# A change to a kernel

A Trainium2 kernel in raw Bass. Each change is traced through the code before it is run; then its result is given, and at the end why.

## The inputs

From the reference program:

~~~python
D_MODEL = 1024
BATCH = 1
SEQ = 512
DEPTH = 2
N_MIXERS = 2
EPS = 1e-6
NEG_INF = -1e30
HG_HEADS = 8
HG_DK = 128
HG_DV = D_MODEL // HG_HEADS
HG_CHUNK = 64
NSA_HEADS = 16
NSA_KV = 4
NSA_GROUP = NSA_HEADS // NSA_KV
NSA_HD = D_MODEL // NSA_HEADS
CMP_LEN = 32
CMP_STRIDE = 16
SEL_LEN = 64
SEL_TOPK = 16
WINDOW = 512
Q_BLOCK = 32
FORCED_SCORE = 1e4
D_FF = 2816
CONV_W = 3
DEPTH_2 = 1
D_MIX = D_MODEL
ATT_WIDTH = D_MIX // 2
POOL_WIDTH = D_MIX - ATT_WIDTH
HEAD_DIM = 64
N_HEADS = ATT_WIDTH // HEAD_DIM
IDX_HEADS = 4
IDX_DIM = 64
IDX_ROPE_DIM = 32
INDEX_TOPK = 256
POOL_WINDOWS = (2, 4, 8, 16)
N_POOL_GROUPS = len(POOL_WINDOWS)
POOL_CH = POOL_WIDTH // N_POOL_GROUPS
ROPE_THETA = 10000.0
NORM_EPS = 1e-6
Q_BLOCK_2 = 128
IN_SPLITS = (ATT_WIDTH, ATT_WIDTH, ATT_WIDTH, IDX_HEADS * IDX_DIM, IDX_DIM, IDX_HEADS, POOL_WIDTH)
IN_COLS = sum(IN_SPLITS)
_drawn_inputs = setup_inputs
def setup_inputs(seed=0):
    out = dict(first_inputs(seed))
    for name, value in second_inputs(seed + 1).items():
        if name != "x":
            out[name + "_2"] = value
    return out
def setup_inputs(seed=0):
    import zlib
    import numpy as np
    out = dict(_drawn_inputs(seed))
    spreads = {}
    factors = {'norm_mix': 4.153,
     'norm_ffn': 4.608,
     'hg_gnorm': 6.855,
     'nsa_cmp_pe': 4.018,
     'ffn_conv_b': 6.146,
     'ffn1_norm_2': 4.722,
     'mix_norm_2': 4.058,
     'q_norm_2': 8.0,
     'k_norm_2': 8.0,
     'ffn2_norm_2': 7.487,
     'pool_scale_2': 2.713}
    for name, (base, spread) in spreads.items():
        noise = np.random.default_rng([zlib.crc32(name.encode()), seed]).standard_normal(out[name].shape)
        drawn = base * np.exp(spread * noise) if base else spread * noise
        out[name] = __import__('jax').numpy.asarray(drawn.astype(out[name].dtype))
    for name, factor in factors.items():
        out[name] = (out[name] * factor).astype(out[name].dtype)
    return out
~~~

## The kernel

This version passes the check below. Parts that the changes do not touch are left out, as marked.

~~~python
import numpy as np
import concourse.bass as bass
import concourse.mybir as mybir
F32 = mybir.dt.float32
F32R = mybir.dt.float32r
I32 = mybir.dt.int32
ALU = mybir.AluOpType
ACT = mybir.ActivationFunctionType
AX = mybir.AxisListType
P = 128
S = 512
D = 1024
KD = D // P
TT = S // P
# ... lines 15 to 20 left out
FIRST = 5
UP_GROUPS = KF // 2
LN_EXP = 6
LINE = 256
def constants():
    p = np.arange(P)[:, None]
    cols, at = [], {}
    def put(name, a):
        a = np.asarray(a, np.float32).reshape(P, -1)
        at[name] = (sum(c.shape[1] for c in cols), a.shape[1])
# ... lines 31 to 34 left out
    for m in range(5):
        hs = 1 << m
        own = (p // (2 * hs) == f // (2 * hs)) & (p // hs % 2 == 0) & (f // hs % 2 == 1)
# ... lines 38 to 41 left out
    tok = (np.arange(TT)[None, :, None] * P + p[:, :, None])
# ... lines 43 to 45 left out
    for tag, half in (("", 32), ("_i", 16)):
# ... lines 47 to 58 left out
    def up(self, key, by=1):
        self.n += by
        assert (self.name, key) not in self.found, (self.name, key)
        self.found[self.name, key] = self.n
        return self.sem, by
    def more(self, key, by=16):
# ... lines 65 to 67 left out
    def at(self, key):
        if not self.table:
            return self.sem, 1
        return self.sem, self.table[self.name, key]
# ... lines 72 to 74 left out
    def wait_ge(self, sem, value):
        if self.passed.get(sem.name, 0) < value:
            self.e.wait_ge(sem, value)
            self.passed[sem.name] = value
# ... lines 79 to 99 left out
class Kernel:
# ... lines 101 to 125 left out
    def memory(self):
# ... lines 127 to 144 left out
        self.ps = nc.alloc_psum_tensor("ps", [P, 8, S], F32)
# ... lines 146 to 150 left out
        self.rows = sb("vec_rows", [P, 4, P], at=ar + 16384)
# ... lines 152 to 154 left out
        at = ar + 81920 + 5 * 512
# ... lines 156 to 163 left out
        self.nq = sb("nsa_q", [P, 16, S], F32R, at=ar)
        self.nk = sb("nsa_k", [P, 8, S], F32R, at=ar + 32768)
        self.nk_lo = sb("nsa_k_lo", [P, 8, S], F32R, at=self.m_at + 12288)
# ... lines 167 to 172 left out
        at = [self.m_at]
# ... lines 174 to 218 left out
        place = {n: ar + 45056 + 8192 * j for j, n in enumerate(("t1", "t2", "t3", "t4"))}
# ... lines 220 to 253 left out
        io, at, used = self.io, {}, [0] * 4
# ... lines 255 to 272 left out
        self.units, self.loads, self.load_at, self.slot, self.slot_before, self.raw_before = [], [], {}, [], [], []
# ... lines 274 to 276 left out
        def load(key, pieces, slot=None):
# ... lines 278 to 291 left out
        def one(pieces, width=512):
# ... lines 293 to 358 left out
    def moving(self, feature, kt):
        if feature.startswith("t"):
            return self.feat[feature][:, kt, 0, :], self.feat[feature][:, kt, 1, :]
        kt, tok = kt + 4 * (feature[1] == "2"), slice(256 * (feature[2] == "2"), 256 * (feature[2] == "2") + 256)
# ... lines 363 to 379 left out
MOD_BESIDE = [(0, 2, 0), (0, 3, 1), (0, 4, 2), (0, 5, 3), (1, 0, 0), (1, 1, 0), (1, 2, 1), (1, 3, 2), (1, 4, 3), (1, 5, 4)]
POOL_SQUARES = ("hg", "ffn_a", "nsa")
HALVES = (1, 0)
# ... lines 383 to 411 left out
OUT_PAIRS = {"hg": (0, 1, 2, 3), "nsa": (0, 1, 2, 3), "dsa": (2, 3, 0, 1)}
DSA_GROUPS = (("index", 1536, 324), ("k", 512, 512), ("q", 0, 512), ("u", 1860, 512), ("v", 1024, 512))
INDEX, KEYS, QUERIES, POOLED, VALUES = range(5)
# ... lines 415 to 436 left out
        key, slot, pieces = K.loads[n]
# ... lines 438 to 463 left out
    for half in halves_of("ffn_d"):
# ... lines 465 to 484 left out
    tensor_norm_rest(K, "nsa", 5)
# ... lines 486 to 515 left out
    for part in range(2):
# ... lines 517 to 521 left out
        ins = K.nc.tensor.matmul(K.ps[:, bank, n:n + 1], K.m_acc[:, slot, n * P:(n + 1) * P], K.ones[:, 0:1], start=True, stop=True)
# ... lines 523 to 525 left out
    for half in range(2):
        for slot in range(4):
# ... lines 528 to 533 left out
        ins = K.nc.tensor.transpose(K.ps[:, bank + n // 4, n % 4 * P:(n % 4 + 1) * P], K.mod_rows[:, n * P:(n + 1) * P], K.ident)
# ... lines 535 to 550 left out
        bank, total = (4 if tag == "ffn_c" else 0) + n, K.plain_sum[s]
        K.pe.wait_ge(*K["squares_by_vector"].at((s, 7)))
        K.pe.wait_ge(*K["x_new"].at((tag, norm_order(tag)[5])))
        ins = K.nc.tensor.matmul(K.ps[:, bank, :], K.ones, total[:, :], start=True, stop=True)
# ... lines 555 to 558 left out
def tensor_unit_products(K, tag, u, items, done=None, midway=None):
    n = 0
    for at, (out, lhsT, rhs, start, stop) in enumerate(items):
        if midway and 2 * at == len(items):
            midway()
        ins = K.nc.tensor.matmul(out, lhsT, rhs, start=start, stop=stop)
# ... lines 565 to 574 left out
def feature_items(K, u, banks, moving=None, count=KD, by_bank=False, first=0):
# ... lines 576 to 584 left out
def token_items(K, u, banks, width, by_bank=False, features=None, count=KD):
# ... lines 586 to 589 left out
    for kk, t in sorted(order, key=lambda o: o[1]) if by_bank else order:
        kt, w = 2 * u[1] + kk, slice(kk * 512, kk * 512 + width)
        out, tok = K.ps[:, banks[t], 0:width], slice(t * P, (t + 1) * P)
# ... lines 593 to 595 left out
def hid_items(K, u, n, banks, by_token, by_bank=False):
    items, pair = [], n % UP_GROUPS
    hi, lo, hid_hi, hid_lo = K.hi(u), K.lo(u), K.ring_hi[n % 2], K.ring_lo[n % 2]
    order = [(kk, t) for kk in range(2) for t in range(4)]
    for kk, t in sorted(order, key=lambda o: o[1]) if by_bank else order:
        out, opens, ends = K.ps[:, banks[t], :], pair == kk == 0, pair == UP_GROUPS - 1 and kk == 1
        if by_token:
            w, tok = slice(kk * 512, kk * 512 + 512), slice(t * P, (t + 1) * P)
# ... lines 604 to 610 left out
def tensor_first_unit(K, h_tag, u0, banks, width=None):
# ... lines 612 to 630 left out
def tensor_group(K, h_tag, u0, banks, width=None, beside=None, tag=None, midway=None, first=False):
# ... lines 632 to 640 left out
        at = (u0 + u, pairs[u])
# ... lines 642 to 672 left out
    at, banks, before = K.unit["hg", n, gi] + u, range(4, 8), beside_levels(i - 1) if i else ("q", 1, 3)
# ... lines 674 to 678 left out
        ins = K.nc.tensor.matmul(out, lhsT, rhs, start=start, stop=stop)
# ... lines 680 to 690 left out
def tensor_hgrn_mix(K):
    nc, pe = K.nc, K.pe
    def scores(m, h):
        n = level_number(m, h)
        q, _, k = hgrn_tiles(K, h)
        if m < 0:
            evac_wait(K, pe, ("hg", "q", n % 4))
            evac_wait(K, pe, ("hg", "q", h))
            pe.wait_ge(*K["small_vec"].at(("k", h)))
        else:
            pe.wait_ge(*K["hg_key"].at(made_with(h, max(m, 1))))
            if m:
                pe.wait_ge(*K["hg_query"].at(made_with(h, m)))
        if m == 6:
            pe.wait_ge(*placed(K, level_number(5, 4 + h) if h < 2 else n - 2))
        elif n >= 4:
            pe.wait_ge(*placed(K, n - 4))
        for c in range(TT):
            first, second = slice(c * P, c * P + 64), slice(c * P + 64, (c + 1) * P)
            if m == 6:
                ins = nc.tensor.matmul(K.ps[0:64, level_bank(m, h), second], k[:, first], q[:, second], start=True, stop=True)
            elif m == 5:
                s, t = c * P, c * P + 64
                nc.tensor.matmul(K.ps[0:32, level_bank(m, h), s + 32:s + 64], k[:, s:s + 32], q[:, s + 32:s + 64], start=True, stop=True)
                ins = nc.tensor.matmul(K.ps[64:96, level_bank(m, h), t + 32:t + 64], k[:, t:t + 32], q[:, t + 32:t + 64], start=True, stop=True)
            else:
                nc.tensor.matmul(K.ps[0:64, level_bank(m, h), first], k[:, first], q[:, first], start=True, stop=True)
                ins = nc.tensor.matmul(K.ps[64:P, level_bank(m, h), second], k[:, second], q[:, second], start=True, stop=True)
        ins.then_inc(*K["hg_scores"].up(n))
# ... lines 720 to 744 left out
    def output(h):
# ... lines 746 to 752 left out
        else:
            pe.wait_ge(*K["squared"].at(("head", h - 2)))
# ... lines 755 to 761 left out
    def square_sum(h):
        pe.wait_ge(*K["squared"].at(("head", h)))
# ... lines 764 to 782 left out
        for after, fn in ((2, turn), (3, carry), (5, square_sum), (4, output)):
# ... lines 784 to 789 left out
    two = slice(2 * p, 2 * p + 2)
# ... lines 791 to 794 left out
    tile, at = K.decay_at[m] if m else (K.proj[:, 8:16, :].rearrange("p h t -> p (h t)"), 0)
# ... lines 796 to 809 left out
def tensor_out_unit(K, tag, i, u):
    gi, pair = HALVES[i], OUT_PAIRS[tag][u]
    at = K.unit[tag + "_out", gi] + u
    K.pe.wait_ge(*K["h_low"].at((tag + "_out", 2 * pair + 1)))
# ... lines 814 to 816 left out
MOD_AMID = {"ffn_a": (1, 0), "ffn_b": (5, 4)}
MODS_IN_SECOND_HALF = {2: 2, 4: 3, 8: 4}
def tensor_ffn(K, tag):
    pe = K.pe
    before = PLAIN_BEFORE.get(tag)
# ... lines 822 to 838 left out
        tensor_group(K, tag, K.unit[tag, g], up_banks(tag, g), beside=beside if before and g == 0 else None,
                     first=g == 0 and not before)
    if tag in FAST:
        tensor_fast_up(K, tag, emptied)
    for h, half in enumerate(halves_of(tag)):
# ... lines 844 to 847 left out
        for pair in range(UP_GROUPS):
            u, final = K.unit[tag, "down"] + h * UP_GROUPS + pair, pair == UP_GROUPS - 1
            pe.wait_ge(*K["hid_low"].at((tag, h * UP_GROUPS + pair) if tag in FAST else (tag, pair, 1)))
# ... lines 851 to 865 left out
            if tag in MOD_AMID and h == 0 and pair == 8:
                part, slot = MOD_AMID[tag]
                emptied(UP_GROUPS - 1)
                pe.wait_ge(*K["mod_unit_added"].at((1, part, KD - 1)))
                tensor_mod_columns(K, (1, part), slot, 0)
            if tag == "ffn_a" and h and pair in MODS_IN_SECOND_HALF:
                part = MODS_IN_SECOND_HALF[pair]
                pe.wait_ge(*K["x_new"].at((tag, norm_order(tag)[3])))
                pe.wait_ge(*K["mod_unit_added"].at((1, part, KD - 1)))
                tensor_mod_columns(K, (1, part), part - 1, part + 3)
            if h and 1 <= pair < 5:
                if tag == "ffn_d":
                    tensor_store(K, pair - 1, halves_of(tag)[0])
# ... lines 879 to 881 left out
        before = PLAIN_BEFORE[tag]
# ... lines 883 to 888 left out
    before = {"ffn_a": "hg", "ffn_b": "nsa"}[tag]
# ... lines 890 to 900 left out
    pe, ps = K.pe, K.ps
    for g, product in fast_order():
        u, (_, feature, role) = K.unit[tag, g, product], PRODUCTS[product]
        bank, opens = fast_bank(tag, g, role), product in OPENING
# ... lines 905 to 971 left out
        if u < 2:
            hidden(u)
SLOTS = ((3,), (2, 0), (1,))
SLOT_OF = {3: 0, 2: 1, 0: 1, 1: 2}
IN_SLOT = {3: 0, 2: 0, 0: 384, 1: 0}
ROW_AT = {3: 0, 2: 512, 0: 896, 1: 1024}
KEY_AT = {0: 0, 1: 512, 3: 896, 2: 1024}
UNITS = 32
def unit_of(u):
# ... lines 981 to 986 stand in the diff
HEADS = 8
def dsa_kept(K, e, u, bank):
# ... lines 989 to 1004 stand in the diff
        if u:
            kept(u - 1, bank)
        for n, (t, k) in enumerate(tiles):
            at = ROW_AT[t] + k * P
            ins = nc.tensor.transpose(K.ps[:, bank, n * P:(n + 1) * P], K.n_p[u % 3][:, at:at + P], K.ident)
        ins.then_inc(*K["nsa_turned"].up((u, bank)))
    def kept(u, bank):
        pe.wait_ge(*K["nsa_kept_vec" if bank == 5 else "nsa_kept_act"].at((u, bank)))
    def values(v, tiles):
        p, br = v // 2, v % 2
        i = p // 2
        if br == 0 and tiles[0] == 0 and p:
            pe.wait_ge(*K["h_low"].at(("nsa_out", p - 1)))
        for k in tiles:
            kept(2 * v + 1, {0: 4, 1: 5, 3: 5, 2: 6}[k])
            w = (TT - k) * P
            for u in (2 * v, 2 * v + 1):
                ins = nc.tensor.matmul(K.ps[own_rows(u), OUT_BANK, k * P:S], K.nv[:, k, 64 * i + 256 * br:64 * i + 256 * br + 64],
                                       K.n_pT[u % 2][:, KEY_AT[k]:KEY_AT[k] + w], start=br == 0 and k == 0, stop=False)
# ... lines 1024 to 1036 left out
    def compressed_keys():
# ... lines 1038 to 1040 left out
        for rows in (slice(0, 64), slice(64, P)):
            ins = nc.tensor.matmul(K.ps[rows, 6, 0:128], K.w2[0:64, :], hs[0:64, :, :], start=True, stop=True)
# ... lines 1043 to 1047 left out
    def compressed(i, step):
        if step == 0:
# ... lines 1050 to 1052 left out
            for j in range(4):
                head, cols = 4 * i + j, slice(96 - 32 * j, 224 - 32 * j)
                nc.tensor.matmul(K.ps[:, 7, :], K.kc[:, i, cols], K.nq[:, head, :], start=j == 0, stop=False)
                ins = nc.tensor.matmul(K.ps[:, 7, :], K.kc_lo[:, i, cols], K.nq[:, head, :], start=False, stop=j == 3)
# ... lines 1057 to 1061 left out
            ins.then_inc(*K["c_scores"].up(i))
        elif step == 5:
            pe.wait_ge(*K["c_scaled"].at(i))
            for t in range(TT):
                ins = nc.tensor.transpose(K.ps[:, 7, t * P:(t + 1) * P], K.spc[:, t * P:(t + 1) * P], K.ident)
            ins.then_inc(*K["c_turned"].up(i))
    nsa_evac(K, pe, 2)
    nsa_evac(K, pe, 4)
    pe.wait_ge(*K["key_twice"].at((3, 1, 1)))
# ... lines 1071 to 1078 stand in the diff
            tensor_stay_busy(K, 4, 6)
            turn_gates()
        if n == UNITS + 2:
            tensor_out_unit(K, "nsa", 0, 0)
        if n == 0:
            compressed_keys()
        if v is not None:
            values(v, (0, 1, 3, 2))
            if v % 2:
# ... lines 1088 to 1105 left out
        tensor_out_unit(K, "nsa", 0, u)
    K.pe.wait_ge(*K["h_low"].at(("nsa_out", KD - 1)))
    for u in range(4):
        tensor_out_unit(K, "nsa", 1, u)
def dsa_evac(K, e, gi, n):
    e.wait_ge(*K["act_evac"].at(("dsa", gi, n)))
def tensor_dsa_in(K):
    nc, pe = K.nc, K.pe
    def index_heads():
        for n, (cols, rows) in enumerate(((slice(0, P), P), (slice(P, 2 * P), P), (slice(2 * P, 2 * P + 64), 64))):
            dsa_evac(K, pe, INDEX, n)
            pe.wait_ge(*K["rotated_v"].at("i"))
            for t in range(TT):
                ins = nc.tensor.transpose(K.ps[0:rows, n, t * P:(t + 1) * P], K.ti[:, t, cols], K.ident)
            ins.then_inc(*K["index_heads"].up(n))
    def index_scores(t):
# ... lines 1122 to 1125 left out
        for h in range(4):
            rows = own_rows(h)
            if t < 3:
                pe.wait_ge(*K["relu"].at((t + 1, h)))
            nc.tensor.matmul(K.ps[:, h, 0:w], K.iT[rows, h // 2, t * P:(t + 1) * P], K.iT[rows, 2, 0:w], start=True, stop=True) \
# ... lines 1131 to 1170 left out
def tensor_dsa_mix(K):
    nc, pe = K.nc, K.pe
    def scores(u, slot):
        rows, p = own_rows(u), u // 2
        if u:
            pe.wait_ge(*K["dsa_max"].at((u - 1, SLOTS[slot][-1])))
        else:
            dsa_evac(K, pe, VALUES, SCORE_BANKS[slot])
        for t in SLOTS[slot]:
            w, tok = (t + 1) * P, slice(t * P, (t + 1) * P)
            out = K.ps[:, score_bank(t), IN_SLOT[t]:IN_SLOT[t] + w]
            nc.tensor.matmul(out, K.dq_hi[rows, p, tok], K.dk_hi[rows, p, 0:w], start=True, stop=False)
            nc.tensor.matmul(out, K.dq_lo[rows, p, tok], K.dk_hi[rows, p, 0:w], start=False, stop=False)
            nc.tensor.matmul(out, K.dq_hi[rows, p, tok], K.dk_lo[rows, p, 0:w], start=False, stop=True) \
                .then_inc(*K["dsa_scores"].up((u, t)))
    def turn(u, bank):
        tiles = {4: [(t, 0) for t in range(4)], 5: [(1, 1), (2, 1), (3, 1), (3, 3)], 6: [(2, 2), (3, 2)]}[bank]
# ... lines 1188 to 1254 left out
        ins = K.nc.tensor.transpose(K.ps[:, n, j * P:(j + 1) * P], K.xT[:, half * 4 + j, t * P:(t + 1) * P], K.ident)
# ... lines 1256 to 1280 left out
    if fast is not None and fast[2] in ADDED:
        act.wait_ge(*K["pool_sum"].at((*fast[:2], PRODUCTS[fast[2]][0])))
    elif fast is not None and fast[2] in WEIGHTS_IN:
# ... lines 1284 to 1290 left out
def scalar_start(K):
    nc, act = K.nc, K.act
    nc.scalar.dma_start(K.const[:, :], K.io["const"]).then_inc(*K.first_rows_landed.more("all"))
    for tile, first, n, src in K.vec_at.values():
        if tile == 0:
            nc.scalar.dma_start(K.rows[first:first + n, tile, :], src).then_inc(*K.first_rows_landed.more("all"))
# ... lines 1297 to 1299 left out
    for kt in range(KD):
        act.wait_ge(*K["x_turned"].at(kt))
        nc.scalar.activation(K.xT[:, kt, :], K.ps[:, kt % 4, :], ACT.Copy).then_inc(*K["x_in"].up(kt))
# ... lines 1303 to 1323 left out
def scalar_rstd(K, tag):
    act, rstd = K.act, K.scratch[tag][2]
    act.wait_ge(*K["x_squares_summed"].at((tag, norm_order(tag)[-1])))
    K.nc.scalar.activation(rstd[:, :], K.ps[:, norm_bank(tag), :], ACT.Ln, bias=K.eps, scale=1.0 / D).then_inc(*K["rstd"].up((tag, "ln")))
    act.wait_ge(*K["rstd"].at((tag, "ln")))
    K.nc.scalar.activation(rstd[:, :], rstd[:, :], ACT.Exp, scale=-0.5).then_inc(*K["rstd"].up(tag))
def scalar_norm_apply(K, tag, h_tag, bias, need=None):
# ... lines 1331 to 1336 left out
        K.nc.scalar.activation(hi, t, ACT.Identity, bias=bias(kt)).then_inc(*K["h_high"].up((h_tag, kt)))
# ... lines 1338 to 1341 left out
def scalar_norm(K, tag, h_tag, bias, need=None):
# ... lines 1343 to 1353 left out
def scalar_plain_square(K, tag, n):
    kt = norm_order(tag)[n]
    K.act.wait_ge(*K["x_new"].at((tag, kt)))
    for s in PLAIN_SUMS[tag]:
# ... lines 1358 to 1361 left out
        K.nc.scalar.activation(K.plain_sq[s][n % 2][:, :], K.xT[:, kt, :], ACT.Square,
                               scale=K.v["final_norm"][:, kt:kt + 1] if s == "final" else 1.0).then_inc(*K["squared"].up((s, n)))
def scalar_plain_rstd(K, tag):
    nc, act, (s, *second) = K.nc, K.act, PLAIN_SUMS[tag]
    r, bank = (K.rstd_first if second else K.rstd_of[tag])[:, :], 4 if tag == "ffn_c" else 0
    scalar_ln_exp(K)
    act.wait_ge(*K["x_squares_summed"].at((s, "all")))
    ins = nc.scalar.activation(r, K.ps[:, bank, :], ACT.Ln, bias=K.eps, scale=1.0 / D)
    if tag == "ffn_c":
        ins = nc.scalar.activation(K.token_rstd, K.ps[:, bank + 1, 0:TT], ACT.Ln, bias=K.eps, scale=1.0 / D)
    ins.then_inc(*K["rstd"].up((tag, "ln")))
    act.wait_ge(*K["rstd"].at((tag, "ln")))
    ins = nc.scalar.activation(r, r, ACT.Exp, scale=-0.5)
    if tag == "ffn_c":
        ins = nc.scalar.activation(K.token_rstd, K.token_rstd, ACT.Exp, scale=-0.5)
    ins.then_inc(*K["rstd"].up(tag))
    if second:
        r = K.rstd_of[tag][:, :]
        act.wait_ge(*K["final_step"].at("squares"))
        nc.scalar.activation(r, r, ACT.Ln, bias=K.eps, scale=1.0 / D).then_inc(*K["rstd"].up(("final", "ln")))
        act.wait_ge(*K["rstd"].at(("final", "ln")))
        nc.scalar.activation(r, r, ACT.Exp, scale=-0.5).then_inc(*K["rstd"].up("final"))
def scalar_hgrn_in(K):
    nc, act = K.nc, K.act
    F, GT = KD, 3 * KD
    for i, n in enumerate("fq"):
        for gi in range(2):
# ... lines 1389 to 1394 left out
            for j in range(4):
                b, kt = 4 * gi + j, 4 * gi + j
                src = K.ps[:, b, :]
                if n == "f":
                    nc.scalar.activation(K.hg_kk[:, kt, :], src, ACT.Sigmoid, scale=-1.0).then_inc(*K["small_act"].up(("k", kt)))
# ... lines 1400 to 1406 left out
    for u in range(4):
        if u == 3:
            for j in (0, 2):
                summed_beside(K, act, "q", 1, j)
                nc.scalar.activation(K.proj[:, 4 + j, :], K.ps[:, 4 + j, :], ACT.Copy).then_inc(*K["act_evac"].up(("hg", "q", 4 + j)))
# ... lines 1412 to 1414 left out
def scalar_hgrn_mix(K):
    nc, act = K.nc, K.act
    def place(m, h):
        n, hs = level_number(m, h), 1 << m
        act.wait_ge(*K["hg_scores"].at(n))
        act.wait_ge(*placed(K, level_number(4, h)))
        for r in range(0, P, 2 * hs):
            rows, cols = slice(r, r + hs), slice(r + hs, r + 2 * hs)
            ins = nc.scalar.activation(chunks(K.hg_scT[:, h, :])[rows, :, cols], chunks(K.ps[:, level_bank(m, h), :])[rows, :, cols], ACT.Copy)
        ins.then_inc(*K["hg_placed_act"].up(n))
    def keep_turned(h):
# ... lines 1426 to 1428 left out
        nc.scalar.activation(K.hg_kdT[h % 2][:, :], K.ps[:, 4 + h % 2, :], ACT.Copy).then_inc(*K["hg_turned_kept"].up(h))
    def square(h):
        act.wait_ge(*K["hg_out"].at(h))
        nc.scalar.activation(hgrn_tiles(K, h)[2], K.ps[:, 2 + h % 2, :], ACT.Square).then_inc(*K["squared"].up(("head", h)))
    def rstd(h):
# ... lines 1434 to 1436 left out
        nc.scalar.activation(r, K.ps[:, 7, :], ACT.Ln, bias=K.eps, scale=1.0 / P).then_inc(*K["head_rstd"].up((h, "ln")))
        act.wait_ge(*K["head_rstd"].at((h, "ln")))
        nc.scalar.activation(r, r, ACT.Exp, scale=-0.5).then_inc(*K["head_rstd"].up(h))
    def high(h):
        act.wait_ge(*K["gated_g"].at(h))
        nc.scalar.activation(K.h_hi[:, h, :], hgrn_tiles(K, h)[0], ACT.Copy).then_inc(*K["h_high"].up(("hg_out", h)))
# ... lines 1443 to 1452 left out
        tiles = range(4) if n == "g" else (0, 2)
# ... lines 1454 to 1468 left out
        for after, fn in ((2, keep_turned), (5, rstd), (4, square), (6, high)):
# ... lines 1470 to 1503 left out
    K.nc.scalar.add_instruction(mybir.InstLoadActFuncSet(name=K.nc.get_next_instruction_name(), act_func_set_id=LN_EXP, ins=[], outs=[]))
# ... lines 1505 to 1508 left out
def scalar_features(K, tag, u):
    before = PLAIN_BEFORE.get(tag)
# ... lines 1511 to 1515 left out
    if u >= 4:
        name = ("t1", "t3", "t2", "t4")[u - 4]
        K.act.wait_ge(*K["feature_made"].at((tag, name)))
        K.nc.scalar.activation(K.feat[name][:, :, 0, :], K.feat_raw[name][:, :, 1, :], ACT.Copy).then_inc(*K["h_high"].up((tag, name)))
def scalar_fast_up(K, tag, conv):
# ... lines 1521 to 1527 left out
    def begin_conv(g):
# ... lines 1529 to 1532 left out
        for j in range(2):
            f = 2 * g + j
            nc.scalar.activation(K.gate_buf[:, j, :], K.gate_raw[:, j, :], ACT.Identity, bias=bias[:, f:f + 1], scale=wt[:, 2, f:f + 1]) \
            .then_inc(*K["act_evac"].up((tag, "conv", g, j)))
    for n, (g, product) in enumerate(order):
        if 0 < n < len(order) + SPL - 3:
            scalar_split(K, first + n + 3)
        if product == "p1":
# ... lines 1541 to 1543 left out
            nc.scalar.activation(K.u2[:, :, :], first_sum(g), ACT.Copy).then_inc(*K["first_copied"].up((tag, g)))
            if conv is not None and g > PLAIN_GROUPS:
                gate(g - 1)
        elif product == "p2" and conv is not None:
# ... lines 1548 to 1550 left out
            nc.scalar.activation(K.gate_raw[:, :, early], first_sum(g), ACT.Copy).then_inc(*K["act_evac"].up((tag, "gate", g)))
# ... lines 1552 to 1560 left out
def scalar_hid_high(K, tag, n):
    pair, act = n % UP_GROUPS, K.act
# ... lines 1563 to 1566 left out
    act.wait_ge(*K["hid_gated"].at((tag, pair, 1) if pair < PLAIN_GROUPS else (tag, pair)))
    K.nc.scalar.activation(K.ring_hi[n % 2][:, :, :], K.hid[:, 2 * pair:2 * pair + 2, :], ACT.Copy).then_inc(*K["hid_high"].up((tag, n)))
def scalar_ffn(K, tag, conv=False):
    nc, act = K.nc, K.act
    for g in range(PLAIN_GROUPS if tag in FAST else UP_GROUPS):
# ... lines 1572 to 1586 left out
        for j in range(0 if tag in FAST else 2):
            act.wait_ge(*K["hid_gated"].at((tag, g, j)))
            nc.scalar.activation(K.hid_hi[:, 2 * g + j, :], K.cb[j][:, :], ACT.Copy).then_inc(*K["hid_high"].up((tag, g, j)))
# ... lines 1590 to 1615 left out
def scalar_x_by_token(K, t, half):
# ... lines 1617 to 1619 left out
    K.nc.scalar.activation(K.out_tok[:, t, half * 512:(half + 1) * 512], K.ps[:, 4 + t, :], ACT.Copy).then_inc(*K["x_by_token_kept"].up(t))
def scalar_nsa_in(K):
    nc, act = K.nc, K.act
    def evac(gi, n):
        b = 4 * (gi % 2) + n
        act.wait_ge(*K["unit_multiplied"].at(K.unit["nsa", gi] + 3))
        if gi == 0:
            for half in range(2):
                ins = nc.scalar.activation(K.nc_kv[0:64, n // 2, n % 2 * 2 + half, :], K.ps[64 * half:64 * half + 64, b, :], ACT.Copy)
            ins.then_inc(*K["act_evac"].up(("nsa", gi, n)))
# ... lines 1630 to 1636 stand in the diff
                ins = nc.scalar.activation(K.nk[own, 2 * n + half, :], K.ps[own, b, :], ACT.Copy)
            ins.then_inc(*K["act_evac"].up(("nsa", gi, n)))
        elif n % 2 == 0:
            nc.scalar.activation(K.nv[:, n, :], K.ps[:, b, :], ACT.Copy).then_inc(*K["act_evac"].up(("nsa", gi, n)))
    for gi in range(6):
        u0 = K.unit["nsa", gi]
        if gi == 5:
            for n in range(4):
                evac(4, n)
        for u in range(4):
# ... lines 1647 to 1652 left out
def scalar_nsa_mix(K):
    nc, act = K.nc, K.act
    def weights(u, t):
        at, w = ROW_AT[t], (t + 1) * P
        sc, j = K.n_p[u % 3][:, at:at + w], u % 3
        act.wait_ge(*K["nsa_max"].at((u, t)))
        nc.scalar.activation(sc, sc, ACT.Exp, bias=K.n_mx[:, j, t:t + 1], scale=-1.0, accum_out=K.n_rs[:, j, t:t + 1]) \
            .then_inc(*K["nsa_exp"].up((u, t)))
    def keep_turned(u, bank):
        at, w = {4: (0, 512), 6: (1024, 256)}[bank]
# ... lines 1663 to 1665 left out
        nc.scalar.activation(K.n_pT[u % 2][:, at:at + w], K.ps[:, bank, 0:w], ACT.Copy).then_inc(*K["nsa_kept_act"].up((u, bank)))
    def high(p):
        act.wait_ge(*K["nsa_pair"].at(p))
        nc.scalar.activation(K.h_hi[:, p, :], K.ps[:, OUT_BANK, :], ACT.Copy).then_inc(*K["h_high"].up(("nsa_out", p)))
# ... lines 1670 to 1673 left out
    def compressed(i, step):
        if step == 0:
# ... lines 1676 to 1678 left out
            nc.scalar.activation(K.c_sT[:, :], K.ps[:, 7, :], ACT.Copy).then_inc(*K["c_kept"].up(i))
# ... lines 1680 to 1682 left out
        elif step == 5:
# ... lines 1684 to 1686 left out
            nc.scalar.activation(K.c_pT[:, :], K.ps[:, 7, :], ACT.Copy).then_inc(*K["c_probs"].up(i))
# ... lines 1688 to 1690 left out
    for n in range(UNITS + 4):
        if n >= 7 and n % 4 == 3:
            high((n - 7) // 4)
# ... lines 1694 to 1707 left out
        if n == 0:
            act.wait_ge(*K["c_value"].at(0))
            act.wait_ge(*K["c_zero"].at("keys"))
            nc.scalar.activation(K.kc[:, :, 96:128], K.ps[:, 6, 0:128].rearrange("p (a b) -> p a b", a=4), ACT.Copy) \
# ... lines 1712 to 1714 left out
def scalar_dsa_in(K):
    nc, act = K.nc, K.act
    def index_heads():
        act.wait_ge(*K["rotated_v"].at("i"))
        for n in range(2):
            act.wait_ge(*K["index_heads"].at(n))
            nc.scalar.activation(K.iT[:, n, :], K.ps[:, n, :], ACT.Copy).then_inc(*K["index_kept"].up(n))
        act.wait_ge(*K["index_heads"].at(2))
        nc.scalar.activation(K.iT[0:64, 2, :], K.ps[0:64, 2, :], ACT.Copy)
        nc.scalar.activation(K.iT[64:P, 2, :], K.ps[0:64, 2, :], ACT.Copy).then_inc(*K["index_kept"].up(2))
# ... lines 1725 to 1736 left out
    def head_rstd(name, n):
        ss = K.ss[:, n, :]
        act.wait_ge(*K["head_summed"].at(name))
        nc.scalar.activation(ss, ss, ACT.Ln, bias=K.eps, scale=1.0 / 64).then_inc(*K["head_rstd"].up(("dsa", name, "ln")))
        act.wait_ge(*K["head_rstd"].at(("dsa", name, "ln")))
        nc.scalar.activation(ss, ss, ACT.Exp, scale=-0.5).then_inc(*K["head_rstd"].up(("dsa", name)))
    def heads_high(name, dst, base, scale):
        for p in range(4):
            act.wait_ge(*K["heads_turned"].at((name, p)))
            nc.scalar.activation(dst[:, p, :], K.ps[:, base + p, :], ACT.Copy, scale=scale).then_inc(*K["heads_high"].up((name, p)))
    def evac(gi, n):
# ... lines 1748 to 1756 left out
        nc.scalar.activation(dst[:, n, :], K.ps[:, 4 * (gi % 2) + n, 0:width], ACT.Copy,
                             scale=1.0 if gi == POOLED else K.token_rstd[:, n:n + 1]).then_inc(*K["act_evac"].up(("dsa", gi, n)))
# ... lines 1759 to 1788 left out
def scalar_dsa_mix(K):
    nc, act = K.nc, K.act
    def weights(u, t):
        at, w = ROW_AT[t], (t + 1) * P
# ... lines 1793 to 1796 left out
    def keep_turned(u, bank):
        at, w = {4: (0, 512), 6: (1024, 256)}[bank]
# ... lines 1799 to 1801 left out
        nc.scalar.activation(K.d_pT[u % 2][:, at:at + w], K.ps[:, bank, 0:w], ACT.Copy).then_inc(*K["dsa_kept_act"].up((u, bank)))
    def high(v):
        act.wait_ge(*K["dsa_out"].at(v))
        nc.scalar.activation(K.h_hi[:, v, :], K.ps[:, OUT_BANK, :], ACT.Copy).then_inc(*K["h_high"].up(("dsa_out", v)))
    def pool_mean(n):
        d = K.pool_buf[n % 2][:, n, :]
        act.wait_ge(*K["pool_corrected"].at(n))
        nc.scalar.activation(d, d, ACT.Copy, scale=1.0 / (2 << n)).then_inc(*K["pool_mean"].up(n))
# ... lines 1810 to 1862 left out
def vector_mod_unit(K, m):
    dve, (layer, part, slot), kt = K.dve, MOD_BESIDE[m // KD], m % KD
# ... lines 1865 to 1867 left out
        ins = K.nc.vector.tensor_scalar(acc, raw, c, None, ALU.mult)
    else:
        dve.wait_ge(*K["mod_unit_added"].at((layer, part, kt - 1)))
        ins = K.nc.vector.scalar_tensor_tensor(acc, raw, c, acc, ALU.mult, ALU.add)
    ins.then_inc(*K["mod_unit_added"].up((layer, part, kt)))
def vector_mod_add(K, layer, part, bank):
    K.dve.wait_ge(*K["mod_summed"].at((layer, part)))
    K.nc.vector.tensor_tensor(K.mod[:, layer, part, :], K.ps[:, bank, 0:KD], K.mod_b[:, layer, part, :], ALU.add) \
        .then_inc(*K["mod_ready"].up(f"mod{layer}{part}"))
# ... lines 1877 to 1882 left out
def vector_scales(K, layer, part, gain):
    dst = K.mod[:, layer, part, :]
    K.dve.wait_ge(*K["mod_ready"].at(f"mod{layer}{part}"))
    K.nc.vector.scalar_tensor_tensor(dst, dst, 1.0, K.v[gain][:, layer * KD:(layer + 1) * KD], ALU.add, ALU.mult) \
        .then_inc(*K["mod_ready"].up(f"ms{layer}{part}"))
def vector_start(K):
# ... lines 1889 to 1902 left out
    nc.vector.tensor_tensor(e1, l1, mx, ALU.subtract).then_inc(*K["small_vec"].up("lb_less"))
    dve.wait_ge(*K["small_act"].at("c"))
    for u in range(2 * KD):
        part, kt, slot = u // KD, u % KD, u % FIRST
# ... lines 1907 to 1930 left out
def vector_norm_apply(K, tag, h_tag, scale, bias, need=None):
# ... lines 1932 to 1936 left out
    def low(kt):
        t, hi, lo = nt[kt % 4][:, :], K.h_hi[:, kt, :].bitcast(F32), K.h_lo[:, kt, :]
        dve.wait_ge(*K["h_high"].at((h_tag, kt)))
        nc.vector.scalar_tensor_tensor(lo, t, bias(kt), hi, ALU.add, ALU.subtract).then_inc(*K["h_low"].up((h_tag, kt)))
# ... lines 1941 to 2031 left out
def vector_hgrn_mix(K):
# ... lines 2033 to 2036 left out
        n, (_, _, _, scT, ps) = level_number(-1, 2 * p + 1), hgrn_pair(K, p)
# ... lines 2038 to 2040 left out
    def place(m, p):
        n, hs, (_, _, _, scT, ps) = level_number(m, 2 * p + 1), 1 << m, hgrn_pair(K, p)
        blocks = P // (2 * hs)
        own = lambda ap: ap.rearrange("p (c n a t) -> p c n a t", c=2 * TT, a=2, t=hs)[:, :, :, 1, :]
        mask = halves(K.c2[f"level{m}"].bitcast(I32), hs)[:, :, 1, :].unsqueeze(1).broadcast_to([P, 2 * TT, blocks, hs])
        dve.wait_ge(*K["hg_scores"].at(n))
        dve.wait_ge(*K["hg_placed"].at(n - KD))
        nc.vector.copy_predicated(own(scT), mask, own(ps)).then_inc(*K["hg_placed"].up(n))
# ... lines 2049 to 2109 left out
    def low(h):
# ... lines 2111 to 2148 left out
        for after, fn in ((3, states), (5, normed), (6, low)):
# ... lines 2150 to 2172 left out
def vector_out_proj(K, tag, gain, beside=None):
# ... lines 2174 to 2202 left out
def vector_features(K, tag, u):
# ... lines 2204 to 2208 left out
    def made(name, a, b):
        nc.vector.tensor_tensor(K.feat_raw[name][:, :, 1, :], a, b, ALU.subtract).then_inc(*K["feature_made"].up((tag, name)))
    def low(name):
# ... lines 2212 to 2229 left out
def vector_fast_up(K, tag, conv):
    nc, dve, first, before = K.nc, K.dve, K.unit[tag, PLAIN_GROUPS, "p5"], PLAIN_BEFORE.get(tag)
    gate_buf, gate_raw, u2 = K.gate_buf, K.gate_raw, K.u2[:, :, :]
    early, late = slice(0, 256), slice(256, 512)
    part = lambda g, name: K["up_part"].at((tag, g, name))
    made = lambda g, name: K["up_part"].up((tag, g, name))
    two = lambda g: K.hid[:, 2 * g:2 * g + 2, :]
# ... lines 2237 to 2247 left out
    def gated(g):
        dve.wait_ge(*K["silu"].at((tag, g)))
        dve.wait_ge(*(part(g, "up0") if before is None else part(g, "scaled")))
        nc.vector.tensor_tensor(two(g), two(g), gate_buf[:, :, :], ALU.mult).then_inc(*K["hid_gated"].up((tag, g)))
    order = fast_order()
    for n, (g, product) in enumerate(order):
# ... lines 2254 to 2264 left out
        if product == "p6":
            dve.wait_ge(*K["first_copied"].at((tag, g)))
            nc.vector.tensor_tensor(u2, bank(g, "W"), u2, ALU.subtract).then_inc(*made(g, "u2"))
            dve.wait_ge(*part(g, "u2"))
            nc.vector.tensor_tensor(two(g)[:, :, late], u2, bank(g, "Z"), ALU.add).then_inc(*made(g, "u3"))
            dve.wait_ge(*part(g, "u3"))
            nc.vector.tensor_tensor(two(g)[:, :, late], two(g)[:, :, late], bank(g, "Y"), ALU.subtract).then_inc(*made(g, "up1"))
# ... lines 2272 to 2276 left out
        elif product == "p3":
            late_gate = gate_buf if conv is None else gate_raw
            nc.vector.tensor_tensor(late_gate[:, :, late], bank(g, "Y"), u2, ALU.subtract).then_inc(*made(g, "gate1"))
            if conv is None:
                dve.wait_ge(*part(g, "gate1"))
# ... lines 2282 to 2292 left out
def vector_hid_low(K, tag, n):
    pair, ring = n % UP_GROUPS, n % 2
# ... lines 2295 to 2297 left out
def vector_ffn(K, tag, gain, conv=None):
    nc, dve, cb = K.nc, K.dve, [K.cb_of(tag, j) for j in range(2)]
    before = PLAIN_BEFORE.get(tag)
    if conv is not None:
        wt, bias = K.v[f"conv_w{conv}"].rearrange("p (w k) -> p w k", w=3), K.v[f"conv_b{conv}"]
    for g in range(PLAIN_GROUPS if tag in FAST else UP_GROUPS):
# ... lines 2304 to 2348 left out
        for j in range(0 if tag in FAST else 2):
            hi = K.hid_hi[:, 2 * g + j, :]
            dve.wait_ge(*K["hid_high"].at((tag, g, j)))
            nc.vector.tensor_tensor(K.hid_lo[:, 2 * g + j, :], cb[j], hi.bitcast(F32), ALU.subtract) \
# ... lines 2353 to 2384 left out
def vector_nsa_in(K):
# ... lines 2386 to 2396 left out
    def evac(gi, n):
        b = 4 * (gi % 2) + n
        dve.wait_ge(*K["unit_multiplied"].at(K.unit["nsa", gi] + 3))
        if gi == 0:
            dve.wait_ge(*K["act_evac"].at(("nsa", gi, n)))
            for half in range(2):
                ins = nc.vector.tensor_copy(K.nc_kv[64:P, n // 2, n % 2 * 2 + half, 0:S - 1], K.ps[64 * half:64 * half + 64, b, 1:S])
            ins.then_inc(*K["dve_evac"].up(("nsa", gi, n)))
        elif gi < 3:
# ... lines 2406 to 2413 stand in the diff
            for half in range(2):
                own = own_rows(half)
                ins = nc.vector.tensor_tensor(K.nk_lo[own, 2 * n + half, :], K.ps[own, b, :], K.nk[own, 2 * n + half, :].bitcast(F32),
                                              ALU.subtract)
            ins.then_inc(*K["dve_evac"].up(("nsa", gi, n)))
        elif n % 2:
            nc.vector.tensor_copy(K.nv[:, n, :], K.ps[:, b, :]).then_inc(*K["dve_evac"].up(("nsa", gi, n)))
    for gi in range(6):
        u0 = K.unit["nsa", gi]
# ... lines 2423 to 2441 left out
def vector_nsa_mix(K):
    nc, dve = K.nc, K.dve
    s3 = K.spc[:, :].rearrange("p (r n) -> p r n", n=32)
    def scores(u, t):
        at, w, head = ROW_AT[t], (t + 1) * P, unit_of(u)[1]
        dve.wait_ge(*K["nsa_scores"].at((u, SLOTS[SLOT_OF[t]][-1])))
        dve.wait_ge(*K["nsa_bias"].at(head))
        if u >= 3:
            dve.wait_ge(*K["nsa_turned"].at((u - 3, 6)))
        nc.vector.tensor_tensor_reduce(K.n_p[u % 3][:, at:at + w], K.ps[:, score_bank(t), IN_SLOT[t]:IN_SLOT[t] + w],
                                       K.n_b[head % 2][:, (3 - t) * P:S], -1.0, 3e38, ALU.add, ALU.min, K.n_mx[:, u % 3, t:t + 1]).then_inc(*K["nsa_max"].up((u, t)))
# ... lines 2453 to 2460 left out
    def low(p):
        dve.wait_ge(*K["h_high"].at(("nsa_out", p)))
        nc.vector.tensor_tensor(K.h_lo[:, p, :], K.ps[:, OUT_BANK, :], K.h_hi[:, p, :].bitcast(F32), ALU.subtract) \
            .then_inc(*K["h_low"].up(("nsa_out", p)))
    def compressed_keys():
        kc_p = K.ps[:, 6, 0:128].rearrange("p (a b) -> p a b", a=4)
        dve.wait_ge(*K["c_key_high"].at(0))
        nc.vector.tensor_tensor(K.kc_lo[:, :, 96:128], kc_p, K.kc[:, :, 96:128].bitcast(F32), ALU.subtract).then_inc(*K["c_key_low"].up(0))
    def compressed_value(j):
        rows = slice(32 * j, 32 * j + 31)
        dve.wait_ge(*K["c_value"].at(0))
        dve.wait_ge(*K["c_zero_vec"].at(0))
        nc.vector.tensor_copy(K.vbd[rows, :, j, :], K.ps[rows, 6, 128:384].rearrange("p (g d) -> p g d", g=4)) \
# ... lines 2474 to 2494 left out
    for n in range(UNITS + 4):
        if n >= 7 and n % 4 == 3:
            low((n - 7) // 4)
        if 0 <= n - 3 < UNITS:
            keep_turned(n - 3)
        if n < UNITS:
            scores(n, 3)
        if 1 <= n <= UNITS:
            reciprocal(n - 1)
        if n < UNITS:
            for t in (2, 0, 1):
                scores(n, t)
# ... lines 2507 to 2526 left out
def vector_dsa_in(K):
    nc, dve = K.nc, K.dve
    rounds = iter([(t, n) for t in (3, 2, 1) for n in range(P // 8)])
    def part(t):
# ... lines 2531 to 2607 left out
def vector_dsa_scores(K, u, t):
    nc, dve = K.nc, K.dve
    at, w = ROW_AT[t], (t + 1) * P
    dve.wait_ge(*K["dsa_scores"].at((u, SLOTS[SLOT_OF[t]][-1])))
# ... lines 2612 to 2618 left out
def vector_dsa_mix(K):
# ... lines 2620 to 2624 left out
        at, w = {5: (512, 512), 6: (1024, 256)}[bank]
# ... lines 2626 to 2629 left out
    def low(v):
# ... lines 2631 to 2633 left out
    def pooled_low(n):
        dve.wait_ge(*K["h_high"].at(("dsa_out", 4 + n)))
        nc.vector.scalar_tensor_tensor(K.h_lo[:, 4 + n, :], K.ps[:, 4 + n, :], K.v["pool_scale"][:, n:n + 1],
                                       K.h_hi[:, 4 + n, :].bitcast(F32), ALU.mult, ALU.subtract).then_inc(*K["h_low"].up(("dsa_out", 4 + n)))
# ... lines 2638 to 2706 left out
        two = slice(2 * j, 2 * j + 2)
# ... lines 2708 to 2712 left out
        slot = fast_slot(g, after)
        K.pool.wait_ge(*value)
        out = K.w_raw[slot][:, :].rearrange("p (kk c) -> p kk c", kk=4)
        K.nc.gpsimd.dma_start(out, K.blocks[tag, g, block], accum_op=ALU.add).then_inc(*K.sum_landed[sum_signal(g, after)].up((tag, g, name), 16))
# ... lines 2717 to 2755 left out
def gpsimd_mod_load(K, m):
    layer, part, slot = MOD_BESIDE[m // KD]
# ... lines 2758 to 2760 left out
        before = MOD_BESIDE[(m - ahead) // KD]
# ... lines 2762 to 2809 left out
def gpsimd_nsa(K):
# ... lines 2811 to 2824 left out
    def both_halves(n):
        pool.wait_ge(*K["dve_evac"].at(("nsa", 3, n)))
        for half in range(2):
            own, other, at = own_rows(half), own_rows(half + 1), 2 * n + half
# ... lines 2829 to 2832 left out
    def scale(u):
        i, head, br = unit_of(u)
# ... lines 2835 to 2873 left out
def gpsimd_dsa(K):
    nc, pool = K.nc, K.pool
    def low(u):
# ... lines 2877 to 2898 left out
    def scale(u):
# ... lines 2900 to 2962 left out
~~~

## The check

Each version is built for the chip and then run in the instruction-level simulator with its race detector on. The run must end, and the outputs must be finite and agree with the reference within bounds. A version can fail by a data race, a semaphore race, a deadlock, NaN or inf, wrong values, a read of memory that it has not written, or a refusal by the build. The simulator fills memory that was never written with NaN and refuses most reads of bytes that still belong to an earlier tile.

## Change 1, to the kernel above

~~~diff
--- before.py
+++ after.py
@@ -981,6 +981,10 @@
     return u // 8, u // 4 * 2 + u % 2, u // 2 % 2
 def own_rows(head):
     return slice(64 * (head % 2), 64 * (head % 2) + 64)
+def high_rows(head, t):
+    return own_rows(head + (t in (1, 2)))
+def token_groups(t):
+    return t[:, 128:384], t.rearrange("p (a b) -> p a b", b=P)[:, 0:4:3, :]
 SCORE_BANKS, OUT_BANK = (0, 1, 3), 2
 def score_bank(t):
     return SCORE_BANKS[SLOT_OF[t]]
@@ -989,16 +993,26 @@
     e.wait_ge(*K["dsa_kept_act" if bank == 4 or bank == 6 and u % 2 == 0 else "dsa_kept_vec"].at((u, bank)))
 def tensor_nsa_mix(K):
     nc, pe = K.nc, K.pe
-    def scores(u, slot):
+    def scores(u):
         i, head, br = unit_of(u)
-        if u:
-            pe.wait_ge(*K["nsa_max"].at((u - 1, SLOTS[slot][-1])))
-        for t in SLOTS[slot]:
-            w, tok = (t + 1) * P, slice(t * P, (t + 1) * P)
-            out = K.ps[:, score_bank(t), IN_SLOT[t]:IN_SLOT[t] + w]
+        def place(t):
+            w = (t + 1) * P
+            return w, slice(t * P, w), K.ps[:, score_bank(t), IN_SLOT[t]:IN_SLOT[t] + w]
+        def key_high(t):
+            if u:
+                pe.wait_ge(*K["nsa_max"].at((u - 1, SLOTS[SLOT_OF[t]][-1])))
+            w, tok, out = place(t)
             nc.tensor.matmul(out, K.nq[:, head, tok], K.nk[:, i + 4 * br, 0:w], start=True, stop=False)
-            nc.tensor.matmul(out, K.nq[:, head, tok], K.nk_lo[:, i + 4 * br, 0:w], start=False, stop=True) \
+        def key_low(t):
+            w, tok, out = place(t)
+            rows = high_rows(head, t)
+            nc.tensor.matmul(out, K.nq[rows, head, tok], K.nk_lo[rows, i + 4 * br, 0:w], start=False, stop=True) \
                 .then_inc(*K["nsa_scores"].up((u, t)))
+        for pair in ((3, 2), (0, 1)):
+            for t in pair:
+                key_high(t)
+            for t in pair:
+                key_low(t)
     def turn(u, bank):
         tiles = {4: [(t, 0) for t in range(4)], 5: [(1, 1), (2, 1), (3, 1), (3, 3)], 6: [(2, 2), (3, 2)]}[bank]
         pe.wait_ge(*K["nsa_scaled"].at(u))
@@ -1071,8 +1085,7 @@
     for n in range(UNITS + 3):
         v = (n - 4) // 2 if n % 2 == 0 and n >= 4 else None
         if n < UNITS:
-            for slot in range(3):
-                scores(n, slot)
+            scores(n)
         if n % 2 == 0 and 1 <= n < UNITS:
             compressed((n - 1) // 8, (n - 1) % 8)
         if n == 0:
@@ -1630,7 +1643,9 @@
         elif gi < 3:
             for half in range(2):
                 own, head = own_rows(half), 2 * (n + 4 * (gi - 1)) + half
-                nc.scalar.activation(K.nq[own, head, :], K.ps[own, b, :], ACT.Copy, scale=0.125).then_inc(*K["query_high"].up(("nsa", head)))
+                for rows, part in ((own, 1), (own_rows(half + 1), 0)):
+                    ins = nc.scalar.activation(token_groups(K.nq[rows, head, :])[part], token_groups(K.ps[own, b, :])[part], ACT.Copy, scale=0.125)
+                ins.then_inc(*K["query_high"].up(("nsa", head)))
         elif gi == 3:
             for half in range(2):
                 own = own_rows(half)
@@ -2406,8 +2421,9 @@
             for half in range(2):
                 own, other, head = own_rows(half), own_rows(half + 1), 2 * (n + 4 * (gi - 1)) + half
                 dve.wait_ge(*K["query_high"].at(("nsa", head)))
-                ins = nc.vector.scalar_tensor_tensor(K.nq[other, head, :], K.ps[own, b, :], 0.125, K.nq[own, head, :].bitcast(F32),
-                                                     ALU.mult, ALU.subtract)
+                for high, low, part in ((own, other, 1), (other, own, 0)):
+                    ins = nc.vector.scalar_tensor_tensor(token_groups(K.nq[low, head, :])[part], token_groups(K.ps[own, b, :])[part], 0.125,
+                                                         token_groups(K.nq[high, head, :].bitcast(F32))[part], ALU.mult, ALU.subtract)
             ins.then_inc(*K["dve_evac"].up(("nsa", gi, n)))
         elif gi == 3:
             dve.wait_ge(*K["act_evac"].at(("nsa", 3, n)))
~~~

### Trace

1. The diff, hunk by hunk.
- Hunk 1 adds `high_rows(head, t)` and `token_groups(t)`: part 0 is columns 128:384, part 1 is the column blocks 0:128 and 384:512.
- Hunk 2 turns `scores(u, slot)` into `scores(u)`. The `nk` matmul stays at K=128. The `nk_lo` matmul shrinks to 64 rows. The order becomes high 3, high 2, low 3, low 2, high 0, high 1, low 0, low 1. It touches PSUM banks 0, 1, 3, `nsa_max`, `nsa_scores`.
- Hunk 3 calls `scores(n)` once per unit.
- Hunk 4: ScalarE writes the high part of `nq` in two activations; `query_high` rides on the second.
- Hunk 5: VectorE writes the low part of `nq` in two instructions; `dve_evac` rides on the last.

2. Layout of `nq`. Is the high part where `high_rows` looks for it? ScalarE writes part 1 (tiles 0 and 3) to `own` and part 0 (tiles 1 and 2) to the other half. `high_rows` gives `own_rows(head)` for t = 0, 3 and `own_rows(head + 1)` for t = 1, 2. For head 0: t=3 rows 0:64, t=2 rows 64:128, t=0 rows 0:64, t=1 rows 64:128. These agree. VectorE fills the complement: (low=other, part 1) and (low=own, part 0). All 128 rows by 512 columns are written. `compressed` sums over both halves of `nq`, and the old code needed `kc` alike in both halves, so the swap leaves that sum unchanged.

3. `nk_lo[rows, i + 4 * br]` is now read on either half. The old matmul read all 128 rows of it, so they are written; `both_halves` copies own to other in lines left out. Whether both halves hold the low key is not printed, though the old full product points to it. The dropped term q_lo·k_lo is second order small.

4. Banks. `SLOT_OF` = {3:0, 2:1, 0:1, 1:2}, `SCORE_BANKS` = (0, 1, 3). So t=3 is bank 0 columns 0:512, t=2 bank 1 columns 0:384, t=0 bank 1 columns 384:512, t=1 bank 3 columns 0:256. Does a `start=True` clear an open group's bits? In bank 1 the order is high 2 (start), low 2 (stop), high 0 (start), low 0 (stop). The group of t=2 is closed before high 0 clears the bits, and the clear leaves the data. Banks 0 and 3 have one group each. The accumulation is sound.

5. Row tiles. The Trainium skill, "PSUM — Partial Sum Buffer", states that TensorE writes from different row tiles into one bank and quadrant collide unless software orders them. Low 3 (row tile 0 for an even head) and low 2 (row tile 64) are neighbours, in banks 0 and 1. Low 0 and low 1 are neighbours, in banks 1 and 3. Those pairs are apart. Low 2 and low 0 use different row tiles and both write bank 1, all four quadrants, with no semaphore between them. Two full-array matmuls, high 0 and high 1, stand between, and each needs the rows that low 2 occupies. Across units, low 1 (bank 3) is followed by the full high 3 in bank 0. The overlap of low 2 with low 0 looks excluded by the full matmuls between; a small risk is left there.

6. Waits on `nsa_max`. Old: slot 0 waits (u-1, 3), slot 1 waits (u-1, 0), slot 2 waits (u-1, 1). New `key_high(t)` waits on `SLOTS[SLOT_OF[t]][-1]`: t=3 → 3, t=2 → 0, t=0 → 0, t=1 → 1. Same keys, each before the first write to its bank. For u=0 there is no wait, as before. VectorE makes (u-1, 3), (u-1, 2), (u-1, 0), (u-1, 1) after `nsa_scores` of u-1, which TensorE issued earlier. High 2 now waits for (u-1, 0) before low 3; that depends on unit u-1, on `nsa_turned` (u-4, 6), issued on earlier trips, and on `nsa_bias` of the head, none of which waits for low 3 of unit u. No cycle at u=1, 16 or 31.

7. `nsa_scores` increments come in order (u,3), (u,2), (u,0), (u,1): values 4u+1 to 4u+4, as before. VectorE reads bank 0 after (u,3), bank 1 after (u,0), bank 3 after (u,1). After (u,3) TensorE writes banks 1 and 3 only; after (u,0) it has only low 1 in bank 3 left. Matmuls complete in program order, so no reader shares a bank with a write.

8. Hunk 4, legality and order. The second activation reads PSUM rows 0:64 and writes SBUF rows 64:128, or the reverse; `nc_kv[0:64]` from `ps[64:128]` and `iT[64:P]` from `ps[0:64]` are single-input shifts of this kind. The strided view `[:, 0:4:3, :]` gives two blocks of 128 with step 384 inside the row. The two writes are disjoint, and ScalarE's queue is strict FIFO, so `query_high` on the second covers both. ScalarE's half 1 reads rows 64:128 of bank b while VectorE reads rows 0:64: different quadrants, unchanged.

9. Hunk 5, operands. First instruction (high=own, low=other): input PSUM `ps[own]`, input SBUF `nq[own]`, output `nq[other]`. This is the old shape of partitions. Second instruction (high=other, low=own): input `ps[own]`, input `nq[other]`, output `nq[own]`. For half 0 the PSUM input starts at partition 0 and the SBUF input at partition 64. Is that refused? The Trainium skill, "VectorE: DVE Perf Modes", says the back end compares the start partitions of the SBUF inputs and refuses with NCC_IBIR297 when they differ, and the hang rule concerns two SBUF tensor inputs. Here one input is SBUF, one PSUM, and the scalar 0.125 is an immediate, so there is a single SBUF start and the rule does not fire. The same page tracks start quadrants per memory, which allows for a PSUM and an SBUF input starting apart. One PSUM tensor input is within the limit.

10. Hunk 5, order. Both instructions follow `dve.wait_ge(query_high(head))`, which covers both high parts. The first reads `nq[own]` part 1 and writes `nq[other]` part 1; the second reads `nq[other]` part 0 and writes `nq[own]` part 0. Different columns, so no same-engine read-after-write. Heads differ between halves. `dve_evac` sits on the last of four instructions in a FIFO queue.

11. Weighing. Layout, accumulation flags, waits and counts all close on printed lines. The riskiest new access is low 0 into bank 1 from another row tile than low 2; the line `for t in pair: key_high(t)` puts two full-array matmuls between them. Next come the cross-partition PSUM/SBUF inputs of step 9 and the 64-row float32r matmul, then the lost q_lo·k_lo term. None is shown to fail, so the forecast is a pass.

Verdict before the run: it passes the check (chance of passing: 66 in 100).

### Result

The version failed with a data race.

~~~text
PsumBankConflict: PSUM bank conflict (core 0): PE WRITE(ps) and the earlier PE WRITE(ps) both use PSUM bank 1, partitions 0-31, and nothing orders them: the earlier instruction is PE instruction #4482 and engine PE is only synchronized with PE instructions through #4450. PSUM collision: two Tensor Engine matmuls from different row tiles (stationary operands at SBUF partitions 64 and 0, tiling mode 64x128) write the same PSUM bank quadrant (partitions 0-127 and 0-127) without ordering. The PE array runs different row tiles of one tiling mode concurrently; on trn2 this is NRT error 1004 (PSUM_COLLISION) at 4 or more fp32 columns per matmul and silently wrong sums at 1-2 columns.
Prior Instruction I-6305 :  PE Matmult out=[dt.float32@ps_set+512:[[4096, 128], [1, 384]]] in=[dt.float32r@nsa_k_lo_87_set+262144:[[4096, 64], [1, 384]], dt.float32r@nsa_q_85_set+524544:[[8192, 64], [1, 128]]] start_tensor_calc=False stop_tensor_calc=True tile_size=(64, 128) tile_position=(64, 0)  update:S[nsa_scores]++1
Current Instruction I-6308 :  PE Matmult out=[dt.float32@ps_set+896:[[4096, 128], [1, 128]]] in=[dt.float32r@nsa_k_lo_87_set:[[4096, 64], [1, 128]], dt.float32r@nsa_q_85_set:[[8192, 64], [1, 128]]] start_tensor_calc=False stop_tensor_calc=True tile_size=(64, 128) tile_position=(0, 0)  update:S[nsa_scores]++1
~~~

## Trying a fix

Step 5 found this pair. I-6305 is `key_low(2)`, position (64, 0), `ps` offset 512; I-6308 is `key_low(0)`, position (0, 0), offset 896. PE #4482 exceeds #4450, and the detector does not credit the full matmuls between. `high_rows` must give tiles 2 and 0 one row half, keeping each pair apart without a wait.

~~~diff
--- before.py
+++ after.py
@@ -983,7 +983,8 @@
     return slice(64 * (head % 2), 64 * (head % 2) + 64)
 def high_rows(head, t):
-    return own_rows(head + (t in (1, 2)))
+    return own_rows(head + (t in (0, 2)))
 def token_groups(t):
-    return t[:, 128:384], t.rearrange("p (a b) -> p a b", b=P)[:, 0:4:3, :]
+    blocks = t.rearrange("p (a b) -> p a b", b=P)
+    return blocks[:, 0:4:2, :], blocks[:, 1:4:2, :]
 SCORE_BANKS, OUT_BANK = (0, 1, 3), 2
 def score_bank(t):
~~~

Low 2 and low 0 now share a row tile, so queue order suffices in bank 1; low 3 and low 1 use the other half in banks 0 and 3. Across units `nsa_max` still orders each bank. Both engines place parts through `token_groups`, so high and low halves follow, and no count changes. The new view `1:4:2` and a fault not yet reached, in values or in the shifted operands, are the remaining risks. Chance of passing: 86 in 100.

The patched version passed the check.

The run confirms that tiles 2 and 0 may share bank 1 once both use one row half; it passed in the simulator, and the patched version was not run on a chip. The patch cures the fault by removing the row-tile mismatch, adds no wait, and keeps the 64-row matmuls with neighbours on different row tiles. It gives up only the contiguous `t[:, 128:384]` view. That both halves of `nk_lo` hold the low key, which change and patch alike need, rests on lines of `both_halves` that are left out.

## Why change 1 failed

The deciding rule stands in the message and in the Trainium skill, "PSUM — Partial Sum Buffer": writes from different row tiles of one tiling mode into one bank and quadrant need ordering by software. Before the change both score matmuls used all 128 rows, so no row tiles existed there. An overlap of the two writes on a chip gives error 1004 at these widths; whether full-array matmuls in between prevent it was not run.

The trace in hindsight. Step 5 named the exact pair, then all but dismissed it: "The overlap of low 2 with low 0 looks excluded by the full matmuls between". Its ground was that each full matmul "needs the rows that low 2 occupies", but the rule the step had just cited asks for ordering by software. The printed `key_high(0)` waits only on `nsa_max` of unit u-1, and on nothing at u=0, so no wait covers low 2 in any unit.

Step 11 repeated the error by offering `for t in pair: key_high(t)` as what keeps the pair apart; issue order is not synchronisation between row tiles of one tiling mode. Steps 4 and 6 hold: bank 1 has one open group at a time, and `nsa_max` orders each bank from one unit to the next. The cross-partition inputs, the 64-row float32r matmul and the dropped q_lo·k_lo term remain in the patched version, which passed with them.

To carry over. When a change shrinks matmuls to row tiles, list for each PSUM bank and quadrant the row tiles that write it. Two writes from different row tiles of one tiling mode need a semaphore wait covering the earlier matmul or an explicit drain, or a layout that puts both on one row tile or in different banks or quadrants; the detector credits other matmuls issued in between as neither wait nor drain.
